# A change to a kernel

A Trainium2 kernel in Tile for eight cores. Each change is traced through the code before it is run; then its result is given, and at the end why.

## The inputs

From the reference program:

~~~python
D_MODEL = 1024
BATCH = 1
SEQ = 128
DEPTH = 1
DEC_BATCH = 1
DEC_SEQ = 512
PAST_LEN = 128
GRID_W = 64
N_FOUR_GROUPS = 4
FOUR_GROUP = 128
FOUR_W = N_FOUR_GROUPS * FOUR_GROUP
N_HEADS = 4
HEAD_K = 128
HEAD_V = 128
HGRN_K_W = N_HEADS * HEAD_K
HGRN_V_W = N_HEADS * HEAD_V
D_FF = 2816
CHUNK = 32
N_MOD = 9
EPS = 1e-6
IN_COLS = FOUR_W + 3 * HGRN_K_W + 2 * HGRN_V_W + 2 * D_MODEL
kernel_name = "hybrid_fnet_hgrn2_macaron_diffusion_step"
_drawn_inputs = setup_float32
def setup_float32(seed: int = 0) -> dict:
    key = jax.random.key(0)
    ks = jax.random.split(key, 17)
    n = jax.random.normal
    f32 = jnp.float32
    return {
        "x_prompt": n(ks[0], (BATCH, SEQ, D_MODEL), f32),
        "x_sample": n(ks[1], (DEC_BATCH, DEC_SEQ, D_MODEL), f32),
        "state_hgrn": 0.5 * n(ks[2], (DEC_BATCH, DEPTH, 2, N_HEADS, HEAD_K, HEAD_V), f32),
        "c": n(ks[3], (DEC_BATCH, D_MODEL), f32),
        "c_ctx": n(ks[4], (D_MODEL,), f32),
        "w_mod": 0.5 * D_MODEL ** -0.5 * n(ks[5], (DEPTH, D_MODEL, N_MOD * D_MODEL), f32),
        "b_mod": 0.01 * n(ks[6], (DEPTH, N_MOD * D_MODEL), f32),
        "norm_pre": 1.0 + 0.05 * n(ks[7], (DEPTH, 3, D_MODEL), f32),
        "norm_post": 1.0 + 0.05 * n(ks[8], (DEPTH, 3, D_MODEL), f32),
        "ffn_w_in": D_MODEL ** -0.5 * n(ks[9], (DEPTH, 2, D_MODEL, 2 * D_FF), f32),
        "ffn_w_out": D_FF ** -0.5 * n(ks[10], (DEPTH, 2, D_FF, D_MODEL), f32),
        "w_in": D_MODEL ** -0.5 * n(ks[11], (DEPTH, D_MODEL, IN_COLS), f32),
        "w_four": FOUR_W ** -0.5 * n(ks[12], (DEPTH, FOUR_W, D_MODEL), f32),
        "hgrn_gain": 1.0 + 0.05 * n(ks[13], (DEPTH, HGRN_V_W), f32),
        "w_hgrn": HGRN_V_W ** -0.5 * n(ks[14], (DEPTH, HGRN_V_W, D_MODEL), f32),
        "w_out": D_MODEL ** -0.5 * n(ks[15], (DEPTH, D_MODEL, D_MODEL), f32),
        "lb_logits": 0.5 * n(ks[16], (DEPTH + 1, 2, HGRN_K_W), f32),
    }
def setup_float32(seed=0):
    import zlib
    import numpy as np
    out = dict(_drawn_inputs(seed))
    spreads = {}
    factors = {'state_hgrn': 8.0, 'norm_post': 3.451, 'hgrn_gain': 6.248}
    for name, (base, spread) in spreads.items():
        noise = np.random.default_rng([zlib.crc32(name.encode()), seed]).standard_normal(out[name].shape)
        drawn = base * np.exp(spread * noise) if base else spread * noise
        out[name] = __import__('jax').numpy.asarray(drawn.astype(out[name].dtype))
    for name, factor in factors.items():
        out[name] = (out[name] * factor).astype(out[name].dtype)
    return out
def setup_inputs():
    return {k: jnp.asarray(v).astype(jnp.bfloat16) for k, v in setup_float32(0).items()}
~~~

## The kernel

This version passes the check below. Parts that the changes do not touch are left out, as marked.

~~~python
import numpy as np
import concourse.bass as bass
from concourse import mybir
AF = mybir.ActivationFunctionType
ALU = mybir.AluOpType
BF = mybir.dt.bfloat16
F32 = mybir.dt.float32
I32 = mybir.dt.int32
GROUPS = [list(range(8))]
D = 1024
KT = 8
FF = 352
HT = [(0, 128), (128, 128), (256, 96)]
EPS = 1e-6
LEVELS = (64, 32, 16)
RC, RR, RQ = -2.502279370065361, 1.2635614835234765, (-0.8379350324279482, 0.6923508244933989)
SHARE = {
    "W1": "W0", "hT30": "hT10", "hT31": "hT11", "Wm": "W0", "wo2": "wmB",
    "rcv0_01": "rcv0", "rcv1_01": "rcv1", "rcv0_11": "rcv2", "rcv1_11": "rcv3",
    "rcv0_02": "rcv0", "rcv1_02": "rcv1", "rcv0_12": "rcv2", "rcv1_12": "rcv3", "ya0": "wmB", "ya1": "W0",
    "th": "x00", "lf": "x01", "cc_": "x10", "ct": "x11", "dg0": "x02", "dg1": "x12", "gsnd": "snd0", "eq": "hT10", "ek": "hT11",
    "Dl0": "junk", "Dl1": "junk2", "Dl2": "xo", "ma0": "G1", "mb0": "A2", "ma1": "B2", "sall": "wq", "yr": "k2", "orc": "kf",
    "wmA": "am", "yo0": "xo", "yo1": "wz", "b30x": "b10x", "b31x": "b11x", "osnd": "Eq", "ysnd": "uT",
}
BLK = (0, 1, 3, 4)
def input_shard_spec():
    allax = ("core_a", "core_b", "hbm")
    return {
        "ffn_w_out": (None, None, allax, None),
        "state_hgrn": (None, None, "hbm", ("core_a", "core_b"), None, None),
        "lb_logits": (None, "hbm", ("core_a", "core_b")),
    }
def _tables():
# ... lines 34 to 43 left out
    for h in range(2):
        half = slice(64 * h, 64 * h + 64)
        ch[h, :, 64 * h:64 * h + 64] = cp[:, half] / 16
        ch[h, :, 128 + 64 * h:192 + 64 * h] = -sp[:, half] / 16
    masks = np.zeros((2, 128, 4, 128))
    s, t = np.meshgrid(np.arange(128), np.arange(128), indexing="ij")
    for li, L in enumerate(LEVELS):
        same = (s // (2 * L)) == (t // (2 * L))
# ... lines 52 to 60 left out
BLK = (0, 1, 3, 4)
class Plan:
    def __init__(self):
        self.ev, self.tasks, self.pe, self.dve, self.act, self.n = {}, [], 0.0, 0.0, 0.0, 0
        self.fill = None
    def spawn(self, gen, bias=0.0, at=0.0):
        self.n += 1
        t = {"g": gen, "ready": at, "bias": bias, "n": self.n, "want": None}
        self.tasks.append(t)
        self._next(t)
    def _next(self, t):
        try:
            w = next(t["g"])
            t["want"] = w if isinstance(w, str) else tuple(w) + (0, 0, 0, True, 0)[len(w):]
        except StopIteration:
            self.tasks.remove(t)
    def done(self, name, lat=0.0):
        self.ev[name] = self.now + lat
    def run(self):
        while self.tasks:
# ... lines 81 to 103 left out
            else:
                pe, lat, dve, wait, act = w
                end = st
                if pe:
# ... lines 108 to 115 left out
                if dve:
                    self.dve = max(self.dve, t0 if wait else st) + dve
                    if wait:
                        end = max(end, self.dve)
                t["ready"] = end + lat
            self.now = t["ready"]
            self._next(t)
def kernel(tc, ins, outs):
    with tc.manual_schedule():
        _kernel(tc, ins, outs)
def _kernel(tc, ins, outs):
# ... lines 127 to 139 left out
    V, A_, P_, T_ = nc.vector, nc.scalar, nc.gpsimd, nc.tensor
    plan = Plan()
# ... lines 142 to 144 left out
    with pool as sb, psb as pb, psd as pd:
        cnt = [0]
        def S(shape, dt=BF, name=None, tag=None, bufs=None):
            cnt[0] += 1
            nm = name or f"t{cnt[0]}"
            kw = {}
            if bufs is not None:
                kw["bufs"] = bufs
            return sb.tile(shape, dt, name=nm, tag=tag or SHARE.get(nm, nm), **kw)
        def big(dt=F32):
            cnt[0] += 1
            return pb.tile([128, 512 if dt == F32 else 1024], dt, name=f"big{cnt[0]}", tag="big")
        def mm(o, l, r, st, sp):
            T_.matmul(o, lhsT=l, rhs=r, start=st, stop=sp)
        def flat(t):
            return t[:].rearrange("p a b -> p (a b)")
        cspecs, copen, K = [], {}, {}
        def coll(name, shapes):
            cspecs.append((name, shapes))
        def cadvance():
            if not cspecs:
                copen.clear()
                return
            name, shapes = cspecs.pop(0)
            tiles = [S(sh, dt, nm) for sh, dt, nm in shapes]
            cm = tc.collective(replica_groups=GROUPS, shared_outs=[t[:] for t in tiles], sems=len(tiles))
            cc = cm.__enter__()
            copen.update(name=name, cm=cm, cc=cc, tiles=tiles, i=0, w=0, inc=[])
        def csend(name, src, pat, gather, wait=True):
            assert copen["name"] == name, (copen["name"], name)
            i, cc, tl = copen["i"], copen["cc"], copen["tiles"]
            kw = {"repeat" if gather else "rearrange": pat}
            inc = cc.remote_dma_broadcast_einops(tl[i][:], src, remote_sem=cc.sems[i], **kw)
            copen["inc"].append(inc)
            copen["i"] += 1
            if wait:
                cwait(name)
            return tl[i]
        def cwait(name):
            assert copen["name"] == name, (copen["name"], name)
            w, cc, tl = copen["w"], copen["cc"], copen["tiles"]
            cc.wait_inc(cc.sems[w], copen["inc"][w], acquire=[tl[w][:]])
            copen["w"] += 1
            if copen["w"] == len(tl):
                copen["cm"].__exit__(None, None, None)
                cadvance()
        coll("mA", [([128, 8, 4], F32, "mAe")])
        coll("mB", [([128, 8, 14], F32, "mBe")])
        for b in range(2):
            f_ = [([128, 8, 4, 40], BF, f"rcv{i}_{b}1") for i in range(2)]
            if b == 0:
                coll("f10", f_)
            else:
                coll("h20f11", [([128, 8, KT, 40], BF, "hT20")] + f_)
                coll("h21", [([128, 8, KT, 40], BF, "hT21")])
        coll("gab", [([128, 8, 2, 80], BF, "grc")])
        coll("y", [([128, 8, 80], BF, "yr")])
        coll("o", [([128, 8, 80], BF, "orc")])
        for b in range(2):
            coll(f"h3{b}", [([128, 8, KT, 40], BF, f"hT3{b}")])
        for b in range(2):
            coll(f"f2{b}", [([128, 8, 4, 40], BF, f"rcv{i}_{b}2") for i in range(2)])
            if b == 0:
                coll("kv", [([128, 8, 128], BF, "sall")])
        for b in range(2):
            coll(f"out{b}", [([40, 8, D], BF, f"ya{b}")])
        cadvance()
        onesd = S([128, 128], BF, "onesd")
        V.memset(onesd[:], 0.5 / D)
        warm = pd.tile([128, 512], F32, name="warm", tag="warm")
        def fill(n):
            for _ in range(n):
                mm(warm[:, 0:128], onesd[:], onesd[:], True, True)
        plan.fill = fill
        ld = nc.sync.dma_start
        ld2 = nc.scalar.dma_start
        rowsB = S([16, 128], BF, "rowsB")
        ident = S([128, 128], BF, "ident")
        rowsA = S([126, 128], BF, "rowsA")
        wmA = S([128, KT, 256], BF, "wmA")
# ... lines 225 to 243 left out
        def load_ffn(i, split, mid=lambda: None):
            src = ins["ffn_w_in"][0, i].rearrange("(k p) c -> p k c", p=128)
            W = K.pop("W2t") if i else S([128, 2 * KT * FF + 3 * D], BF, f"W{i}")
            wg = W[:, 0:KT * FF].rearrange("p (k c) -> p k c", k=KT)
            wu = W[:, KT * FF:2 * KT * FF].rearrange("p (k c) -> p k c", k=KT)
            wo = W[:, 2 * KT * FF:].rearrange("p (t c) -> p t c", t=3)
            n = KT // split
            def inp(j):
                ld(wg[:, n * j:n * j + n, :], src[:, n * j:n * j + n, bass.ds(pid * FF, FF)])
                ld(wu[:, n * j:n * j + n, :], src[:, n * j:n * j + n, bass.ds(pid * FF + 2816, FF)])
            inp(0)
            def rest():
                for j in range(1, split):
                    inp(j)
                mid()
                ld(wo[:, 0:2, :], ins["ffn_w_out"][0, i, 0:256, :].rearrange("(t p) c -> p t c", p=128))
                ld(wo[0:96, 2, :], ins["ffn_w_out"][0, i, 256:352, :])
            return (wg, wu, wo), rest
        def mid():
            for t in range(3):
                ld(xs[1, t][0][:], xs[1, t][1])
        W1, w1rest = load_ffn(0, 2, mid)
        def gate(t):
            P_.memset(t[0:1, 0, 0:1], 0.0)
# ... lines 268 to 289 left out
        def newton(u, n, nm, rows=128):
            y, a, h = (S([rows, n], F32, nm + c) for c in "yah")
            V.tensor_scalar(y[:].bitcast(I32), u.bitcast(I32), -0.5, float(0x5F3759DF - 0x400000), ALU.mult, ALU.add)
            V.tensor_tensor(a[:], y[:], y[:], op=ALU.mult)
            V.tensor_tensor(a[:], a[:], u, op=ALU.mult)
            V.scalar_tensor_tensor(out=h[:], in0=a[:], scalar=RQ[0], in1=a[:], op0=ALU.add, op1=ALU.mult)
            V.scalar_tensor_tensor(out=y[:], in0=a[:], scalar=RR, in1=y[:], op0=ALU.subtract, op1=ALU.mult)
            V.scalar_tensor_tensor(out=y[:], in0=h[:], scalar=RQ[1], in1=y[:], op0=ALU.add, op1=ALU.mult)
            return y
# ... lines 299 to 304 left out
        def mods(p, w, i):
            for k in range(KT):
                mm(p[:, 2 * i:2 * i + 2], w[:, k, 128 * i:128 * i + 128], cond[:, k, :], k == 0, k == KT - 1)
        def mods_send(p, nt, nm):
            own = S([128, nt * 2], F32, nm + "o")
            V.tensor_copy(own[:], p[:, 0:2 * nt])
            return csend(nm, own[:], "R p f -> S p R f", True)
        def mods2(ev, nt, base, nm):
            md = S([128, 8 * nt, 2], F32, nm + "m")
            V.tensor_tensor(md[:], ev[:].rearrange("p r (i t) -> p (r i) t", t=2),
                            prm[:, base:base + 8 * nt].unsqueeze(2).to_broadcast([128, 8 * nt, 2]), op=ALU.add)
            return md
        junk = S([128, D], BF, "junk")
        junk2 = S([128, D], BF, "junk2")
        def sumsq(b, t):
            x_, n = xs[b, t][0], 128 if t < 2 else 64
            if t == 1:
                V.scalar_tensor_tensor(out=junk2[0:n, :], in0=x_[:], scalar=1.0, in1=x_[:], op0=ALU.mult,
                                       op1=ALU.mult, accum_out=ssb[b][0:n, t:t + 1])
            else:
                A_.activation(junk[0:n, :], x_[:], AF.Square, accum_out=ssb[b][0:n, t:t + 1])
        def scale_x(b):
            u = S([128, 3], F32, f"su{b}")
            V.tensor_scalar(u[:], ssb[b][:], 0.5 / D, 0.5 * EPS, ALU.mult, ALU.add)
            r = newton(u[:], 3, f"rn{b}")
            for t in range(3):
                x_, n = xs[b, t][0], 128 if t < 2 else 64
                V.tensor_scalar(x_[:], x_[:], r[0:n, t:t + 1], RC, ALU.mult, ALU.mult)
# ... lines 333 to 340 left out
        xo = S([80, D], BF, "xo")
# ... lines 342 to 350 left out
        wz, wq, wv, wu_ = (S([128, KT, 128], BF, n_) for n_ in ("wz", "wq", "wv", "wu_"))
# ... lines 352 to 370 left out
        KORD = ((0, 0), (1, 0), (0, 1), (1, 1), (0, 2), (1, 2), (2, 0), (2, 1))
        def x_transposes(b, ks, pt, t):
            x_, n = xs[b, t][0], 128 if t < 2 else 64
            for j, k in enumerate(ks):
                T_.transpose(pt[:, 320 * j + 128 * t:320 * j + 128 * t + n], x_[:, 128 * k:128 * k + 128], ident[0:n, 0:n])
        def x_evac(b, k, pt, j):
            h = hT1[b]
            for ty, o, i_ in ((1, h[:, k, :, 0:32], pt[:, 320 * j:320 * j + 256].rearrange("p (a b) -> p a b", a=8)),
                              (0, h[:, k, :, 32:40], pt[:, 320 * j + 256:320 * j + 320].rearrange("p (a b) -> p a b", a=8))):
                if k not in K3[1]:
                    V.tensor_scalar(o, i_, a1[:, k, ty:ty + 1], sh1[:, k, ty:ty + 1], ALU.mult, ALU.add)
                else:
                    A_.activation(o, i_, AF.Identity, scale=a1[:, k, ty:ty + 1], bias=sh1[:, k, ty:ty + 1])
        fill(12)
        pts = [big(BF) for _ in K3]
        for t in range(3):
            for ks_, pt in zip(K3, pts):
# ... lines 388 to 390 left out
        def pre_coef(sc, i, nm):
            a = S([128, KT, 2], F32, nm)
            V.scalar_tensor_tensor(out=a[:], in0=sc, scalar=1.0,
                                   in1=prm[:, 72 + 8 * i:80 + 8 * i].unsqueeze(2).to_broadcast([128, KT, 2]),
                                   op0=ALU.add, op1=ALU.mult)
            return a
        a1 = pre_coef(sc1, 0, "a1")
        def h1cols(b):
            return lambda k: hT1[b][:, k, :, :].rearrange("p a b -> p (a b)")
        def f11_send(i, snd):
            pat = "R p S a f -> S p R a f"
            if i == 0:
                yield "h2s0"
                rcvs["f1", 1, 0] = csend("h20f11", snd[:], pat, False, wait=False)
                plan.done("f110s")
                yield "h20"
                cwait("h20f11")
                plan.done("f110", 3.4)
                plan.done("f110w")
            else:
                yield "f110w"
                yield (0, 1.0)
                rcvs["f1", 1, 1] = csend("h20f11", snd[:], pat, False)
                plan.done("f111", 2.4)
                gate(wu_)
                Wm = S([128, 2 * KT * FF + 3 * D], BF, "Wm")
                K["wlg"] = Wm[:, 0:4096].rearrange("p (k c) -> p k c", k=KT)
                K["ttok"] = [Wm[:, 4096 + 2048 * i:6144 + 2048 * i].rearrange("p (t c) -> p t c", t=2) for i in range(2)]
                ld(wu_[:], wi[:, :, bass.ds(head * 128, 128)])
                ld(wgab[:], wi[:, :, bass.ds(pid * 256 + 3072, 256)])
                ld(tch[:], d_ch[bass.ds(dr, 1), :, :].rearrange("a p c -> p (a c)"))
                ld(ttokp[:], d_tokp[:, :])
        def ffn_task(nm, b, mv, W, first=None, wait=None):
            wg, wu, wo = W
            hid, pend = [], []
            if wait:
                yield wait
            def flush():
                while pend:
                    pend.pop(0)()
            def silu(pg, m):
                sg = S([128, 320], BF, tag="sg", bufs=2)
                A_.activation(sg[0:m, :], pg[0:m, 0:320], AF.Silu)
                return sg
            def gate_up(pu, sg, t, m):
                hd = S([128, 320], BF, tag=f"hid{t}", bufs=2)
                V.tensor_tensor(hd[0:m, :], pu[0:m, 0:320], sg[0:m, :], op=ALU.mult)
                hid.append(hd)
# ... lines 439 to 487 left out
        def add_pieces(nm, b, p, i):
            r_ = rcvs[nm, b, i]
            for R in range(8):
                mm(p[:, 0:160], ident[:], r_[:, R, :, :].rearrange("p a f -> p (a f)"), R == 0, R == 7)
        def meansq(sq, n, w, on):
            pn = big()
            mm(pn[:, 0:w], eps1[:], one1[0:1, 0:w], True, False)
            mm(pn[:, 0:w], eps2[:], one1[0:1, 0:w], False, False)
            for k in range(n):
                mm(pn[:, 0:w], on[:], sq[:, k, :] if n > 1 else sq, False, k == n - 1)
            return pn
        def residual(p_fn, parts, x, G, nm, out, sq_done=lambda: None):
            sq = S([128, KT, 40], BF, tag="sq", bufs=2)
            mg = S([128, KT, 40], F32, tag="mg", bufs=2)
# ... lines 502 to 543 left out
        def mod(m):
            return K["mB"][:, 8 * (m - 2):8 * (m - 1), :]
        def expand(c, nm):
            e = S([128, KT, 40], F32, nm)
            P_.tensor_copy(e[:, :, 0:32], c[:, :, 1:2].to_broadcast([128, KT, 32]))
            P_.tensor_copy(e[:, :, 32:40], c[:, :, 0:1].to_broadcast([128, KT, 8]))
            K[nm] = e
        def post_coef(g, i, f, nm):
            a = S([128, KT, 2], F32, nm)
            V.scalar_tensor_tensor(out=a[:], in0=g, scalar=f,
                                   in1=prm[:, 96 + 8 * i:104 + 8 * i].unsqueeze(2).to_broadcast([128, KT, 2]),
                                   op0=ALU.mult, op1=ALU.mult)
            return a
        dd, omd, sgn, nsgn, ndd = (dirt[:, i:i + 1] for i in range(5))
# ... lines 558 to 562 left out
        def second_x_task():
            yield (0, 3.3)
            for n_, ks_ in enumerate(K3):
                yield (0.55, 0)
                pt = big(BF)
                for t in range(3):
                    x_transposes(1, ks_, pt, t)
                yield (0, 0.1)
                for j, k in enumerate(ks_):
                    yield (0, 0, 0 if n_ == 1 else 0.54, False)
                    x_evac(1, k, pt, j)
            plan.done("h1B", 1.0)
# ... lines 575 to 611 left out
        x1, h2, hT2 = [None, None], [None, None], [None, None]
        def pieces_fn(nm, b):
            def f(p, i):
                yield f"{nm}{b}{i}"
                yield (0.65, 0.2)
                add_pieces(nm, b, p, i)
            return f
        def bound1(b):
            o = [None]
            yield f"f1{b}1"
            yield "mB"
            yield from residual(pieces_fn("f1", b), 2, xT[:, :, 40 * b:40 * b + 40], K["G1"], f"b1{b}", o,
                                lambda: plan.done(f"b1{b}s"))
            x1[b] = o[0]
            yield from prenorm(x1[b], K["A2"], K["B2"], f"b1{b}p", o)
            h2[b] = o[0]
            yield (0, 0)
            pat = "R p a f -> S p R a f"
            if b == 0:
                hT2[b] = csend("h20f11", h2[b][:], pat, True, wait=False)
                plan.done("h2s0")
                sent = plan.now
                yield "f110s"
                cwait("h20f11")
                plan.ev["h20"] = sent + 2.8
            else:
                hT2[b] = csend("h21", h2[b][:], pat, True)
                plan.done("h21", 3.0)
            yield (0, 0.2)
            if b == 1:
                gate(K["wlg"])
                ld(K["wlg"], wi[:, :, 2560:3072])
                for i in range(2):
                    ld(K["ttok"][i], d_tok[256 * i:256 * i + 256, :].rearrange("(t p) c -> p t c", p=128))
                ld(wh[:], ins["w_hgrn"][0].rearrange("(k p) c -> p k c", p=128))
                for i in range(4):
                    ld(wo2[:, 2 * i:2 * i + 2, :], ins["w_out"][0].rearrange("(k p) c -> p k c", p=128)[:, 2 * i:2 * i + 2, :])
        th = S([128, 640], F32, "th")
        lf = S([128, 640], F32, "lf")
        qs = S([128, 640], BF, "qs")
        tq = S([128, 640], BF, "tq")
        ks = S([128, 640], BF, "ks")
        vT = S([128, 640], BF, "vT")
        uT = S([128, 640], BF, "uT")
        cc_ = S([128, 640], F32, "cc_")
        ct = S([128, 640], F32, "ct")
        vv = S([128, 640], BF, "vv")
        gsnd = S([128, 8, 2, 80], BF, "gsnd")
        def proj(w, b, out, act):
            p = big()
            out.append(p)
            h = hT2[b]
            s0, p0 = (0, 256) if b == 0 else (64, 0)
            yield (0.53, 0)
            for k in range(KT):
                if k == 4:
                    yield (0.8, 0, 0, True, act)
                mm(p[:, s0:s0 + 256], w[:, k, :], h[:, :, k, 0:32], k == 0, k == KT - 1)
            for k in range(KT):
                mm(p[:, p0:p0 + 64], w[:, k, :], h[:, :, k, 32:40], k == 0, k == KT - 1)
        def qs_task(b, p):
            yield (0, 0.6)
            yield (0, 0, 0.4)
            c = slice(320 * b, 320 * b + 320)
            V.scalar_tensor_tensor(out=qs[:, c], in0=tq[:, c], scalar=1.0, in1=p[:, 0:320], op0=ALU.add, op1=ALU.mult)
            plan.done(f"qs{b}")
        def ln_task(b):
            c = slice(320 * b, 320 * b + 320)
            if b == 0:
                yield "b11s"
            else:
                yield (0, 0.5)
            yield (0, 0.1, 0, True, 1.85)
            A_.activation(lf[:, c], th[:, c], AF.Ln, scale=hl[:, 0:1], bias=hl[:, 1:2])
            plan.done(f"lf{b}")
            plan.act += 1.28
        def inproj_task(b):
            yield f"h2{b}"
            c = slice(320 * b, 320 * b + 320)
            o = []
            yield from proj(wz, b, o, 0.32)
            A_.activation(th[:, c], o[-1][:, 0:320], AF.Tanh, scale=0.5)
            (V if b == 0 else P_).tensor_scalar(ks[:, c], th[:, c], hl[:, 2:3], hl[:, 0:1], ALU.mult, ALU.add)
            if b == 0:
                plan.dve += 0.36
            plan.spawn(ln_task(b), bias=1.0, at=plan.now)
            yield from proj(wq, b, o, 0.32)
            A_.activation(tq[:, c], o[-1][:, 0:320], AF.Tanh, scale=0.5)
            plan.spawn(qs_task(b, o[-1]), bias=0.5, at=plan.now)
            yield from proj(wv, b, o, 0.32)
            A_.copy(vT[:, c], o[-1][:, 0:320])
            plan.done(f"v{b}", 0.5)
            plan.done(f"vp{b}")
        def extra_task(b):
            yield f"vp{b}"
            c = slice(320 * b, 320 * b + 320)
            o = []
            yield from proj(wu_, b, o, 0.32)
            A_.copy(uT[:, c], o[-1][:, 0:320])
            plan.done(f"u{b}", 0.5)
            for i in range(2):
                yield (0.65, 0)
                p = big()
                for k in range(KT):
                    if k == 4:
                        yield (0.65, 0, 0, True, 0.32)
                    mm(p[:, 0:320], wgab[:, k, 128 * i:128 * i + 128], hT2[b][:, :, k, :], k == 0, k == KT - 1)
                tg = S([128, 320], F32, tag="tgab", bufs=2)
                A_.activation(tg[:], p[:, 0:320], AF.Tanh, scale=0.5)
                P_.tensor_scalar(gsnd[:, :, i, 40 * b:40 * b + 40], tg[:].rearrange("p (a b) -> p a b", a=8), 0.5, 0.5, ALU.mult, ALU.add)
            if b == 1:
                yield (0, 1.0)
                K["grc"] = csend("gab", gsnd[:], "R p S a f -> S p R a f", False)
                plan.done("gab", 2.5)
        def blk(t, b, lo=0, hi=640):
            return t[:, lo:hi].rearrange("p (n b) -> p n b", b=b)
        dce = S([128, 5], F32, "dce")
        dcm = S([128, 5], F32, "dcm")
        Eq = S([128, 640], BF, "Eq")
        Ek = S([128, 640], BF, "Ek")
        q2 = S([128, 640], BF, "q2")
        k2 = S([128, 640], BF, "k2")
        kf = S([128, 640], BF, "kf")
        kb = S([128, 640], BF, "kb")
        Aa = S([128, 4, 640], BF, "am")
        eq = S([128, 640], F32, "eq")
        ek = S([128, 640], F32, "ek")
        dec = S([128, 5], F32, "dec")
        GR = ((0, 256), (256, 640))
        def hgrn_task(g):
            lo, hi = GR[g]
            w = hi - lo
            nb = w // 128
            b0 = lo // 128
            c = slice(lo, hi)
            def bk(t, b):
                return t[:, 0:w].rearrange("p (n b) -> p n b", b=b)
            f = w / 256
            sub_eng = P_ if g == 1 else V
            yield f"lf{g}"
            yield (0, 0.1, 0.58 * f)
            V.tensor_tensor_scan(cc_[:, c], amask[:, c], lf[:, c], 0.0, ALU.mult, ALU.add)
            yield (0, 0.1, 0.4 * f)
            V.scalar_tensor_tensor(out=ct[:, c], in0=lf[:, c], scalar=ndd, in1=cc_[:, c], op0=ALU.mult, op1=ALU.add)
            Dl, El = [None] * 4, [None] * 4
            def level_sub(li):
                Dl[li] = S([128, 384], F32, tag=SHARE.get(f"Dl{li}", f"Dl{li}"))
                if li < 3:
                    L = LEVELS[li]
                    ref = blk(cc_, 2 * L, lo, hi)[:, :, L - 1:L].to_broadcast([128, w // (2 * L), 2 * L])
                    eng = sub_eng if li < 2 else V
                    eng.tensor_tensor(bk(Dl[li], 2 * L), blk(ct, 2 * L, lo, hi), ref, op=ALU.subtract)
                else:
                    ref = blk(cc_, 16, lo, hi)[:, :, 7:8].to_broadcast([128, w // 16, 16])
                    V.tensor_tensor(bk(Dl[li], 16), blk(ct, 16, lo, hi), ref, op=ALU.subtract)
                    V.tensor_scalar(Dl[li][:, 0:w], Dl[li][:, 0:w], 40.0, -40.0, ALU.min, ALU.max)
            def level_exp(li):
                E = S([128, 384], BF, tag="El", bufs=2)
                E2 = E
                if li < 3:
                    L = LEVELS[li]
                    A_.activation(bk(E, 2 * L)[:, :, 0:L], bk(Dl[li], 2 * L)[:, :, 0:L], AF.Exp, scale=-1.0)
                    A_.activation(bk(E, 2 * L)[:, :, L:], bk(Dl[li], 2 * L)[:, :, L:], AF.Exp)
                else:
                    A_.activation(E[:, 0:w], Dl[li][:, 0:w], AF.Exp, scale=sgn)
                    E2 = S([128, 384], BF, "El2")
                    A_.activation(E2[:, 0:w], Dl[li][:, 0:w], AF.Exp, scale=nsgn)
                El[li] = (E, E2)
            def level_mul(li):
                E, E2 = El[li]
                X = S([128, 384], BF, tag="Xl", bufs=2)
                Y = S([128, 384], BF, tag="Yl", bufs=2)
                V.tensor_tensor(X[:, 0:w], qs[:, c], E[:, 0:w], op=ALU.mult)
                V.tensor_tensor(Y[:, 0:w], ks[:, c], E2[:, 0:w], op=ALU.mult)
                return X, Y
            def level_mm(li, X, Y):
                pa = big()
                for n in range(nb):
                    mm(pa[:, 128 * n:128 * n + 128], Y[:, 128 * n:128 * n + 128], X[:, 128 * n:128 * n + 128], True, True)
                return pa
            def level_mask(li, pa):
                V.tensor_tensor(blk(Aa[:, li, :], 128, lo, hi), pa[:, 0:w].rearrange("p (n b) -> p n b", b=128),
                                maskt[:, li:li + 1, :].to_broadcast([128, nb, 128]), op=ALU.mult)
            if g == 1:
                level_sub(0)
                level_sub(1)
            yield (0, 0.1, 0.2 + 0.75 * f)
            nbb = lambda t: blk(t, 128, lo, hi)
            V.tensor_scalar(dce[:, b0:b0 + nb], nbb(cc_)[:, :, 127], dd, None, ALU.mult)
            V.tensor_scalar(dcm[:, b0:b0 + nb], nbb(cc_)[:, :, 127], omd, None, ALU.mult)
            V.scalar_tensor_tensor(out=nbb(eq), in0=nbb(ct), scalar=sgn,
                                   in1=dce[:, b0:b0 + nb].unsqueeze(2).to_broadcast([128, nb, 128]), op0=ALU.mult, op1=ALU.add)
            V.scalar_tensor_tensor(out=nbb(ek), in0=nbb(ct), scalar=nsgn,
                                   in1=dcm[:, b0:b0 + nb].unsqueeze(2).to_broadcast([128, nb, 128]), op0=ALU.mult, op1=ALU.add)
            yield (0, 0, 0, True, 0.1 + 0.6 * f)
            A_.activation(dec[:, b0:b0 + nb], nbb(cc_)[:, :, 127], AF.Exp)
            A_.activation(Ek[:, c], ek[:, c], AF.Exp)
            A_.activation(Eq[:, c], eq[:, c], AF.Exp)
            exp_done = plan.now
            if g == 0:
                for li in (0, 1):
                    yield (0, 0, 0.34 * f, False)
                    level_sub(li)
            yield (0, 0, 0.34 * f, False)
            level_sub(2)
            yield (0, 0, 0.6 * f, False)
            level_sub(3)
            yield (0, 0, 0, True, 0.4 * f)
            level_exp(0)
            yield f"qs{g}"
            yield f"v{g}"
            yield (0.2, 0, 0, True, 0.25 * f)
            pvt = big(BF)
            for n in range(nb):
                T_.transpose(pvt[:, 128 * n:128 * n + 128], vT[:, lo + 128 * n:lo + 128 * n + 128], ident[:])
            A_.copy(vv[:, c], pvt[:, 0:w])
            yield (0, 0.1, 0.42 * f)
            V.tensor_tensor(k2[:, c], ks[:, c], Ek[:, c], op=ALU.mult)
            V.tensor_tensor(q2[:, c], qs[:, c], Eq[:, c], op=ALU.mult)
            yield (0.2, 0.1)
            pk = big(BF)
            for n in range(nb):
                T_.transpose(pk[:, 128 * n:128 * n + 128], k2[:, lo + 128 * n:lo + 128 * n + 128], ident[:])
            yield (0, 0, 0, True, 1.1 * f)
            level_exp(1)
            A_.activation(kf[:, c], pk[:, 0:w], AF.Copy, scale=omd)
            A_.activation(kb[:, c], pk[:, 0:w], AF.Copy, scale=dd)
            if g == 1:
                V.tensor_copy(kf[:, 256:384], pk[:, 0:128])
            plan.done(f"kf{g}", 0.9)
            yield (0, 0.1, 0.42 * f)
            xy = level_mul(0)
            yield (0.2 * f, 0.2)
            pa = level_mm(0, *xy)
            for li in (1, 2, 3):
                yield (0, 0.1, 0.42 * f)
                xy = level_mul(li)
                if li < 3:
                    level_exp(li + 1)
                    plan.act += 0.4 * f
                yield (0, 0.0, 0.36 * f)
                level_mask(li - 1, pa)
# ... lines 854 to 858 left out
        def cols(t, n):
            return t[:, 128 * BLK[n]:128 * BLK[n] + 128]
        gg = {}
        def g_task(b):
            yield "v1"
            yield (0.9, 0)
            p = big()
            for i in range(4):
                for k in range(KT):
                    mm(p[:, 40 * i:40 * i + 40], K["wlg"][:, k, 128 * i:128 * i + 128], h2[b][:, k, :], k == 0, k == KT - 1)
            g_ = S([128, 160], F32, f"gg{b}")
            tg = S([128, 160], F32, f"tg{b}")
            A_.activation(tg[:], p[:, 0:160], AF.Tanh, scale=0.5)
            yield (0, 0.4)
            V.scalar_tensor_tensor(out=g_[:], in0=tg[:], scalar=1.0, in1=p[:, 0:160], op0=ALU.add, op1=ALU.mult)
            P_.tensor_tensor(g_[:].rearrange("p (a b) -> p a b", a=4), g_[:].rearrange("p (a b) -> p a b", a=4),
                             hgain[:].unsqueeze(2).to_broadcast([128, 4, 40]), op=ALU.mult)
            gg[b] = g_
        def state_task():
            yield "kf0"
            yield "kf1"
            yield (0.5, 0)
            pkv = big()
            for j in range(3):
                mm(pkv[:, 128 * j:128 * j + 128], cols(kf, j), cols(vv, j), True, False)
                mm(pkv[:, 128 * j:128 * j + 128], cols(kb, 3 - j), cols(vv, 3 - j), False, True)
            mm(pkv[:, 384:512], kf[:, 256:384], vv[:, 256:384], True, True)
            yield (0, 0.1, 0.4)
            dA = S([128, 5], F32, "dA")
            dB = S([128, 5], F32, "dB")
            V.tensor_scalar(dA[:], dec[:], omd, None, ALU.mult)
            V.tensor_scalar(dB[:], dec[:], dd, None, ALU.mult)
            for j in range(3):
                V.tensor_tensor(dA[:, BLK[j]:BLK[j] + 1], dA[:, BLK[j]:BLK[j] + 1], dB[:, BLK[3 - j]:BLK[3 - j] + 1], op=ALU.add)
            SA = S([128, 4, 128], BF, "SA")
            SB = S([128, 4, 128], BF, "SB")
            cur = st0
            for j in range(4):
                A_.activation(SA[:, j, :], cur[:], AF.Copy, scale=omd)
                V.tensor_scalar(SB[:, 3 - j, :], cur[:], dd, None, ALU.mult)
                if j < 3:
                    yield (0, 0.1, 0.26)
                    nx = S([128, 128], F32, f"st{j + 1}")
                    V.scalar_tensor_tensor(out=nx[:], in0=cur[:], scalar=dA[:, BLK[j]:BLK[j] + 1], in1=pkv[:, 128 * j:128 * j + 128],
                                           op0=ALU.mult, op1=ALU.add)
                    cur = nx
            sfin = S([128, 128], BF, "sfin")
            A_.copy(sfin[:], pkv[:, 384:512])
            K["sfin"], K["SA"], K["SB"] = sfin, SA, SB
            plan.done("state", 0.8)
        def kv_task():
            yield "f201"
            yield (0, -2.0)
            sall = csend("kv", K["sfin"][:], "R p f -> S p R f", True)
            plan.done("kvs", 0.0)
            yield (0, 3.0)
            for d_ in range(2):
                ld(outs[2][0, 0, d_].rearrange("h k v -> k h v"), sall[:, d_::2, :])
        def o_task():
            yield "state"
            yield "lv0"
            yield "lv1"
            po = [big(), big()]
            osnd = S([128, 8, 2, 40], BF, "osnd")
            for n in (0, 1, 2, 3, 4):
                yield (0.35, 0)
                pt_ = po[0] if n < 2 else po[1]
                o_ = pt_[:, 128 * n:128 * n + 128] if n < 2 else pt_[:, 128 * (n - 2):128 * (n - 2) + 128]
                cs = slice(128 * n, 128 * n + 128)
                if n != 2:
                    j = BLK.index(n)
                    mm(o_, K["SA"][:, j, :], q2[:, cs], True, False)
                    mm(o_, K["SB"][:, j, :], q2[:, cs], False, False)
                for li in range(4):
                    mm(o_, vv[:, cs], Aa[:, li, cs], n == 2 and li == 0, li == 3)
                if n == 1:
                    A_.mul(osnd[:, :, 0, 0:32], po[0][:, 0:256].rearrange("p (a b) -> p a b", a=8), 0.5)
                if n == 2:
                    A_.mul(osnd[:, :, :, 32:40].rearrange("p s b f -> p b s f"), po[1][:, 0:128].rearrange("p (b s f) -> p b s f", b=2, s=8), 0.5)
            A_.mul(osnd[:, :, 1, 0:32], po[1][:, 128:384].rearrange("p (a b) -> p a b", a=8), 0.5)
            yield "ys"
            yield (0, 0.3)
            K["orc"] = csend("o", osnd[:].rearrange("p s b f -> p s (b f)"), "R p S f -> S p R f", False)
            plan.done("os")
            K["W2t"] = S([128, 2 * KT * FF + 3 * D], BF, "W1")
            P_.memset(K["W2t"][0:1, 0:1], 0.0)
            K["W2"], w2rest = load_ffn(1, 2)
            w2rest()
            plan.done("o", 2.0)
        def four_task():
            yield "u0"
            yield "u1"
            PQ = S([128, 5, 256], BF, "PQ")
            for n0, n1 in ((0, 2), (2, 4), (4, 5)):
                yield (0.25, 0)
                pp = big()
                for n in range(n0, n1):
                    mm(pp[:, 256 * (n - n0):256 * (n - n0) + 256], uT[:, 128 * n:128 * n + 128], tch[:], True, True)
                A_.copy(PQ[:, n0:n1, :].rearrange("p a b -> p (a b)"), pp[:, 0:256 * (n1 - n0)])
            yield (0, 1.5)
            py, pyp = big(), big()
            yield (1.0, 0)
            for n in range(4):
                q_ = PQ[:, BLK[n], :]
                mm(py[:, 0:512], q_[:, 0:128], K["ttok"][n // 2][:, n % 2, 0:512], n == 0, False)
                mm(py[:, 0:512], q_[:, 128:256], K["ttok"][n // 2][:, n % 2, 512:1024], False, n == 3)
                if n == 1:
                    yield (1.2, 0)
            mm(pyp[:, 0:128], PQ[:, 2, 0:128], ttokp[:, 0:128], True, False)
            mm(pyp[:, 0:128], PQ[:, 2, 128:256], ttokp[:, 128:256], False, True)
            yield (0, 0)
            ysnd = S([128, 8, 2, 40], BF, "ysnd")
            A_.copy(ysnd[:, :, :, 0:32].rearrange("p s b f -> p b s f"), py[:, 0:512].rearrange("p (b s f) -> p b s f", b=2, s=8))
            A_.copy(ysnd[:, :, :, 32:40].rearrange("p s b f -> p b s f"), pyp[:, 0:128].rearrange("p (b s f) -> p b s f", b=2, s=8))
            yield "gab"
            yield (0, -2.0)
            K["yr"] = csend("y", ysnd[:].rearrange("p s b f -> p s (b f)"), "R p S f -> S p R f", False)
            plan.done("ys", 0.0)
            yield (0, 2.0)
            plan.done("y", 0)
        x2, hT3 = [None, None], [None, None]
        ma = {}
        def fl(ap):
            return ap.rearrange("p r i f -> p (r i) f")
        def v40(p):
            return p[:, 0:320].rearrange("p (a b) -> p a b", b=40)
        def brancha_task(b):
            yield "y"
            yield "gab"
            yield "os"
            p = big()
            for k in range(KT):
                if k % 2 == 0:
                    yield (0.5, 0)
                for r in range(8):
                    mm(p[:, 40 * k:40 * k + 40], wf[:, r // 2, 128 * k:128 * k + 128], K["yr"][:, r, 40 * b:40 * b + 40], r == 0, r == 7)
            yield (0, 0, 0.4)
            m_ = S([128, KT, 40], F32, f"ma{b}")
            V.tensor_tensor(m_[:], v40(p), fl(K["grc"][:, 0:4, :, 40 * b:40 * b + 40]), op=ALU.mult)
            ma[b] = m_
            plan.done(f"ba{b}", 0.3)
        def front_task():
            yield "o"
            yield (0, 0, 0.45)
            os_ = S([128, 4, 80], F32, "os_")
            ov = K["orc"][:].rearrange("p (h d) f -> p h d f", d=2)
            V.tensor_tensor(os_[:], ov[:, :, 0, :], ov[:, :, 1, :], op=ALU.add)
            osq = S([128, 4, 80], BF, "osq")
# ... lines 1007 to 1041 left out
            V.tensor_tensor(m_[:], v40(p), fl(K["grc"][:, 4:8, :, 40 * b:40 * b + 40]), op=ALU.mult)
# ... lines 1043 to 1048 left out
            def p_fn(p, i):
                yield (0.85, 0.2)
                for kk in range(4):
                    k = 4 * i + kk
                    for r in range(KT):
                        mm(p[:, 40 * kk:40 * kk + 40], wo2[:, r, 128 * k:128 * k + 128], mg_[:, r, :], r == 0, r == KT - 1)
# ... lines 1055 to 1064 left out
        def ffn2_task(b):
            yield f"h3{b}"
            yield from ffn_task("f2", b, lambda k: hT3[b][:, :, k, :], K["W2"])
        def final_task(b):
            yield f"f2{b}1"
            o = [None]
            yield from residual(pieces_fn("f2", b), 2, x2[b][:], K["G3"], f"b3{b}", o)
            x3b = S([128, KT, 40], BF, f"x3b{b}")
            A_.copy(x3b[:], o[0][:])
            yield (0, 0.4)
            yield (0.5, 0, 0.35)
            pt3 = big(BF)
            for k in range(KT):
                T_.transpose(pt3[0:40, 128 * k:128 * k + 128], x3b[:, k, :], ident[:])
            yo = S([40, D], BF, f"yo{b}")
            V.tensor_copy(yo[:, 0:512], pt3[0:40, 0:512])
            A_.copy(yo[:, 512:1024], pt3[0:40, 512:1024])
            yield "f2s"
            yield (0, 0)
            ya = csend(f"out{b}", yo[:], "R p f -> S p R f", True)
            ld(outs[1][0, 256 * b:256 * b + 256, :].rearrange("(r p) c -> p r c", p=32), ya[0:32, :, :])
            ld(outs[0][0, 64 * b:64 * b + 64, :].rearrange("(r p) c -> p r c", p=8), ya[32:40, :, :])
        plan.spawn(ffn_task("f1", 0, h1cols(0), W1, first=accA), bias=0.3)
        plan.spawn(second_x_task(), bias=0.8)
        plan.spawn(modsB_task(), bias=0.8)
        plan.spawn(bound1(0), bias=0.5)
        plan.spawn(ffn_task("f1", 1, h1cols(1), W1, wait="h1B"), bias=0.2)
        plan.spawn(bound1(1), bias=1.5)
        plan.spawn(inproj_task(0), bias=0.1)
        plan.spawn(hgrn_task(0), bias=0.7)
        plan.spawn(inproj_task(1), bias=0.5)
        plan.spawn(hgrn_task(1), bias=0.6)
        plan.spawn(state_task(), bias=0.4)
        plan.spawn(extra_task(0))
        plan.spawn(extra_task(1))
        plan.spawn(g_task(0))
        plan.spawn(g_task(1))
        plan.spawn(four_task(), bias=0.1)
        plan.spawn(kv_task())
        plan.spawn(o_task(), bias=0.5)
        for b in range(2):
            plan.spawn(brancha_task(b))
        plan.spawn(front_task(), bias=0.6)
        for b in range(2):
            plan.spawn(merge_task(b), bias=0.5 - 0.5 * b)
        for b in range(2):
            plan.spawn(ffn2_task(b))
        for b in range(2):
            plan.spawn(final_task(b), bias=0.5)
        plan.run()
~~~

## The check

Each version is built for the chip and then run in the instruction-level simulator with its race detector on. The run must end, and the outputs must be finite and agree with the reference within bounds. A version can fail by a data race, a semaphore race, a deadlock, NaN or inf, wrong values, a read of memory that it has not written, or a refusal by the build. The simulator fills memory that was never written with NaN and refuses most reads of bytes that still belong to an earlier tile. Tile gives a tile its slot at its first write; tiles of one tag take their slots in the order in which the code first writes them, while other ready work may be reordered; a deadlock over slots is found when the kernel is built.

## Change 1, to the kernel above

~~~diff
--- before.py
+++ after.py
@@ -19,7 +19,7 @@
     "rcv0_01": "rcv0", "rcv1_01": "rcv1", "rcv0_11": "rcv2", "rcv1_11": "rcv3",
     "rcv0_02": "rcv0", "rcv1_02": "rcv1", "rcv0_12": "rcv2", "rcv1_12": "rcv3", "ya0": "wmB", "ya1": "W0",
     "th": "x00", "lf": "x01", "cc_": "x10", "ct": "x11", "dg0": "x02", "dg1": "x12", "gsnd": "snd0", "eq": "hT10", "ek": "hT11",
-    "Dl0": "junk", "Dl1": "junk2", "Dl2": "xo", "ma0": "G1", "mb0": "A2", "ma1": "B2", "sall": "wq", "yr": "k2", "orc": "kf",
+    "Dl0": "junk", "Dl1": "junk2", "Dl2": "xo", "ma0": "G1", "mb0": "A2", "ma1": "B2", "sall": "wq", "yr": "rcv0", "orc": "rcv1",
     "wmA": "am", "yo0": "xo", "yo1": "wz", "b30x": "b10x", "b31x": "b11x", "osnd": "Eq", "ysnd": "uT",
 }
 BLK = (0, 1, 3, 4)
@@ -197,9 +197,7 @@
             else:
                 coll("h20f11", [([128, 8, KT, 40], BF, "hT20")] + f_)
                 coll("h21", [([128, 8, KT, 40], BF, "hT21")])
-        coll("gab", [([128, 8, 2, 80], BF, "grc")])
-        coll("y", [([128, 8, 80], BF, "yr")])
-        coll("o", [([128, 8, 80], BF, "orc")])
+        coll("gyo", [([128, 8, 2, 80], BF, "grc"), ([128, 8, 80], BF, "yr"), ([128, 8, 80], BF, "orc")])
         for b in range(2):
             coll(f"h3{b}", [([128, 8, KT, 40], BF, f"hT3{b}")])
         for b in range(2):
@@ -405,13 +403,13 @@
                 plan.done("f110s")
                 yield "h20"
                 cwait("h20f11")
-                plan.done("f110", 3.4)
+                plan.done("f110", 0.8)
                 plan.done("f110w")
             else:
                 yield "f110w"
                 yield (0, 1.0)
                 rcvs["f1", 1, 1] = csend("h20f11", snd[:], pat, False)
-                plan.done("f111", 2.4)
+                plan.done("f111", 0.7)
                 gate(wu_)
                 Wm = S([128, 2 * KT * FF + 3 * D], BF, "Wm")
                 K["wlg"] = Wm[:, 0:4096].rearrange("p (k c) -> p k c", k=KT)
@@ -635,8 +633,12 @@
                 cwait("h20f11")
                 plan.ev["h20"] = sent + 2.8
             else:
-                hT2[b] = csend("h21", h2[b][:], pat, True)
-                plan.done("h21", 3.0)
+                hT2[b] = csend("h21", h2[b][:], pat, True, wait=False)
+                plan.done("h21s")
+                sent = plan.now
+                yield "h21w"
+                cwait("h21")
+                plan.ev["h21"] = sent + 3.0
             yield (0, 0.2)
             if b == 1:
                 gate(K["wlg"])
@@ -670,9 +672,11 @@
             for k in range(KT):
                 mm(p[:, p0:p0 + 64], w[:, k, :], h[:, :, k, 32:40], k == 0, k == KT - 1)
         def qs_task(b, p):
-            yield (0, 0.6)
+            yield (0, 0.2)
+            yield (0, 0.1, 0, True, 0.32)
+            c = slice(320 * b, 320 * b + 320)
+            A_.activation(tq[:, c], p[:, 0:320], AF.Tanh, scale=0.5)
             yield (0, 0, 0.4)
-            c = slice(320 * b, 320 * b + 320)
             V.scalar_tensor_tensor(out=qs[:, c], in0=tq[:, c], scalar=1.0, in1=p[:, 0:320], op0=ALU.add, op1=ALU.mult)
             plan.done(f"qs{b}")
         def ln_task(b):
@@ -695,8 +699,7 @@
             if b == 0:
                 plan.dve += 0.36
             plan.spawn(ln_task(b), bias=1.0, at=plan.now)
-            yield from proj(wq, b, o, 0.32)
-            A_.activation(tq[:, c], o[-1][:, 0:320], AF.Tanh, scale=0.5)
+            yield from proj(wq, b, o, 0)
             plan.spawn(qs_task(b, o[-1]), bias=0.5, at=plan.now)
             yield from proj(wv, b, o, 0.32)
             A_.copy(vT[:, c], o[-1][:, 0:320])
@@ -721,8 +724,8 @@
                 P_.tensor_scalar(gsnd[:, :, i, 40 * b:40 * b + 40], tg[:].rearrange("p (a b) -> p a b", a=8), 0.5, 0.5, ALU.mult, ALU.add)
             if b == 1:
                 yield (0, 1.0)
-                K["grc"] = csend("gab", gsnd[:], "R p S a f -> S p R a f", False)
-                plan.done("gab", 2.5)
+                K["grc"] = csend("gyo", gsnd[:], "R p S a f -> S p R a f", False, wait=False)
+                plan.done("gab")
         def blk(t, b, lo=0, hi=640):
             return t[:, lo:hi].rearrange("p (n b) -> p n b", b=b)
         dce = S([128, 5], F32, "dce")
@@ -738,6 +741,15 @@
         ek = S([128, 640], F32, "ek")
         dec = S([128, 5], F32, "dec")
         GR = ((0, 256), (256, 640))
+        def vt_task(g):
+            lo, hi = GR[g]
+            yield f"v{g}"
+            yield (0.2, 0, 0, True, 0.3)
+            pvt = big(BF)
+            for n in range((hi - lo) // 128):
+                T_.transpose(pvt[:, 128 * n:128 * n + 128], vT[:, lo + 128 * n:lo + 128 * n + 128], ident[:])
+            A_.copy(vv[:, lo:hi], pvt[:, 0:hi - lo])
+            plan.done(f"vv{g}", 0.5)
         def hgrn_task(g):
             lo, hi = GR[g]
             w = hi - lo
@@ -747,7 +759,6 @@
             def bk(t, b):
                 return t[:, 0:w].rearrange("p (n b) -> p n b", b=b)
             f = w / 256
-            sub_eng = P_ if g == 1 else V
             yield f"lf{g}"
             yield (0, 0.1, 0.58 * f)
             V.tensor_tensor_scan(cc_[:, c], amask[:, c], lf[:, c], 0.0, ALU.mult, ALU.add)
@@ -759,7 +770,7 @@
                 if li < 3:
                     L = LEVELS[li]
                     ref = blk(cc_, 2 * L, lo, hi)[:, :, L - 1:L].to_broadcast([128, w // (2 * L), 2 * L])
-                    eng = sub_eng if li < 2 else V
+                    eng = P_ if li < 2 or g == 0 else V
                     eng.tensor_tensor(bk(Dl[li], 2 * L), blk(ct, 2 * L, lo, hi), ref, op=ALU.subtract)
                 else:
                     ref = blk(cc_, 16, lo, hi)[:, :, 7:8].to_broadcast([128, w // 16, 16])
@@ -782,7 +793,7 @@
                 X = S([128, 384], BF, tag="Xl", bufs=2)
                 Y = S([128, 384], BF, tag="Yl", bufs=2)
                 V.tensor_tensor(X[:, 0:w], qs[:, c], E[:, 0:w], op=ALU.mult)
-                V.tensor_tensor(Y[:, 0:w], ks[:, c], E2[:, 0:w], op=ALU.mult)
+                (P_ if g == 0 or li < 2 else V).tensor_tensor(Y[:, 0:w], ks[:, c], E2[:, 0:w], op=ALU.mult)
                 return X, Y
             def level_mm(li, X, Y):
                 pa = big()
@@ -792,9 +803,12 @@
             def level_mask(li, pa):
                 V.tensor_tensor(blk(Aa[:, li, :], 128, lo, hi), pa[:, 0:w].rearrange("p (n b) -> p n b", b=128),
                                 maskt[:, li:li + 1, :].to_broadcast([128, nb, 128]), op=ALU.mult)
-            if g == 1:
-                level_sub(0)
-                level_sub(1)
+            if g == 0:
+                yield "h21s"
+            for li in range(3 if g == 0 else 2):
+                level_sub(li)
+            if g == 0:
+                plan.done("h21w")
             yield (0, 0.1, 0.2 + 0.75 * f)
             nbb = lambda t: blk(t, 128, lo, hi)
             V.tensor_scalar(dce[:, b0:b0 + nb], nbb(cc_)[:, :, 127], dd, None, ALU.mult)
@@ -808,23 +822,14 @@
             A_.activation(Ek[:, c], ek[:, c], AF.Exp)
             A_.activation(Eq[:, c], eq[:, c], AF.Exp)
             exp_done = plan.now
-            if g == 0:
-                for li in (0, 1):
-                    yield (0, 0, 0.34 * f, False)
-                    level_sub(li)
-            yield (0, 0, 0.34 * f, False)
-            level_sub(2)
+            if g == 1:
+                yield (0, 0, 0.34 * f, False)
+                level_sub(2)
             yield (0, 0, 0.6 * f, False)
             level_sub(3)
             yield (0, 0, 0, True, 0.4 * f)
             level_exp(0)
             yield f"qs{g}"
-            yield f"v{g}"
-            yield (0.2, 0, 0, True, 0.25 * f)
-            pvt = big(BF)
-            for n in range(nb):
-                T_.transpose(pvt[:, 128 * n:128 * n + 128], vT[:, lo + 128 * n:lo + 128 * n + 128], ident[:])
-            A_.copy(vv[:, c], pvt[:, 0:w])
             yield (0, 0.1, 0.42 * f)
             V.tensor_tensor(k2[:, c], ks[:, c], Ek[:, c], op=ALU.mult)
             V.tensor_tensor(q2[:, c], qs[:, c], Eq[:, c], op=ALU.mult)
@@ -839,12 +844,12 @@
             if g == 1:
                 V.tensor_copy(kf[:, 256:384], pk[:, 0:128])
             plan.done(f"kf{g}", 0.9)
-            yield (0, 0.1, 0.42 * f)
+            yield (0, 0.3, 0.21 * f)
             xy = level_mul(0)
             yield (0.2 * f, 0.2)
             pa = level_mm(0, *xy)
             for li in (1, 2, 3):
-                yield (0, 0.1, 0.42 * f)
+                yield (0, 0.1, 0.21 * f if g == 0 or li < 2 else 0.42 * f)
                 xy = level_mul(li)
                 if li < 3:
                     level_exp(li + 1)
@@ -877,6 +882,8 @@
         def state_task():
             yield "kf0"
             yield "kf1"
+            yield "vv0"
+            yield "vv1"
             yield (0.5, 0)
             pkv = big()
             for j in range(3):
@@ -895,7 +902,7 @@
             cur = st0
             for j in range(4):
                 A_.activation(SA[:, j, :], cur[:], AF.Copy, scale=omd)
-                V.tensor_scalar(SB[:, 3 - j, :], cur[:], dd, None, ALU.mult)
+                P_.tensor_scalar(SB[:, 3 - j, :], cur[:], dd, None, ALU.mult)
                 if j < 3:
                     yield (0, 0.1, 0.26)
                     nx = S([128, 128], F32, f"st{j + 1}")
@@ -938,8 +945,11 @@
             A_.mul(osnd[:, :, 1, 0:32], po[1][:, 128:384].rearrange("p (a b) -> p a b", a=8), 0.5)
             yield "ys"
             yield (0, 0.3)
-            K["orc"] = csend("o", osnd[:].rearrange("p s b f -> p s (b f)"), "R p S f -> S p R f", False)
-            plan.done("os")
+            K["orc"] = csend("gyo", osnd[:].rearrange("p s b f -> p s (b f)"), "R p S f -> S p R f", False, wait=False)
+            cwait("gyo")
+            cwait("gyo")
+            plan.done("os", 0.3)
+            cwait("gyo")
             K["W2t"] = S([128, 2 * KT * FF + 3 * D], BF, "W1")
             P_.memset(K["W2t"][0:1, 0:1], 0.0)
             K["W2"], w2rest = load_ffn(1, 2)
@@ -971,11 +981,8 @@
             A_.copy(ysnd[:, :, :, 0:32].rearrange("p s b f -> p b s f"), py[:, 0:512].rearrange("p (b s f) -> p b s f", b=2, s=8))
             A_.copy(ysnd[:, :, :, 32:40].rearrange("p s b f -> p b s f"), pyp[:, 0:128].rearrange("p (b s f) -> p b s f", b=2, s=8))
             yield "gab"
-            yield (0, -2.0)
-            K["yr"] = csend("y", ysnd[:].rearrange("p s b f -> p s (b f)"), "R p S f -> S p R f", False)
+            K["yr"] = csend("gyo", ysnd[:].rearrange("p s b f -> p s (b f)"), "R p S f -> S p R f", False, wait=False)
             plan.done("ys", 0.0)
-            yield (0, 2.0)
-            plan.done("y", 0)
         x2, hT3 = [None, None], [None, None]
         ma = {}
         def fl(ap):
@@ -983,8 +990,6 @@
         def v40(p):
             return p[:, 0:320].rearrange("p (a b) -> p a b", b=40)
         def brancha_task(b):
-            yield "y"
-            yield "gab"
             yield "os"
             p = big()
             for k in range(KT):
@@ -1092,6 +1097,8 @@
         plan.spawn(bound1(1), bias=1.5)
         plan.spawn(inproj_task(0), bias=0.1)
         plan.spawn(hgrn_task(0), bias=0.7)
+        plan.spawn(vt_task(0))
+        plan.spawn(vt_task(1))
         plan.spawn(inproj_task(1), bias=0.5)
         plan.spawn(hgrn_task(1), bias=0.6)
         plan.spawn(state_task(), bias=0.4)
~~~

### Trace

1. Hunks in order.
- SHARE: `yr` goes from the tag of `k2` to `rcv0`, `orc` from `kf` to `rcv1`.
- `coll`: `gab`, `y`, `o` become one `gyo` with three outputs and three semaphores.
- `f110`, `f111`: planner latencies only.
- `bound1(1)`: the `h21` send is split from its wait, around new events `h21s` and `h21w`.
- `qs_task`/`inproj_task`: the `tq` Tanh moves into `qs_task`.
- `extra_task`, `four_task`, `o_task`: three sends without waits, then three `cwait("gyo")`.
- `vt_task`: takes over the `vv` transposes; `state_task` waits on `vv0`, `vv1`.
- `level_sub`, `level_mul`, `SB`: some operations move from VectorE to GpSimd.
- Group 0 now does subs 0 to 2 early, after `h21s`.
- `brancha_task` drops its waits on `y` and `gab`.

2. Slots of `yr` and `orc`. `rcv0_01` is [128,8,4,40] bf16, 2560 bytes per partition; `yr` is [128,8,80], 1280 bytes, so it fits, as does `orc`. The order on tag `rcv0` is `rcv0_01` (opened by `f10`), `yr` (`gyo`), `rcv0_02` (`f20`). The f1 batch 1 pieces use `rcv2` and `rcv3`. Can `gyo` open while `rcv0_01` is still to be read? `gyo` opens in `cadvance` when `cwait("h21")` finishes the list of `h21`. The readers of `rcv0_01` and `rcv1_01` are `add_pieces("f1", 0, ...)` in `bound1(0)`, traced before `h2[0]` is sent, hence long before `h21`. At the other end, `f20` opens only after `h31`; `h30` and `h31` need the merged branches, which read `yr` through `ma[b]` and `orc` through `front_task`. Had `yr` stayed on `k2`, the earlier opening would have come before `k2` was written; the moved tags answer that.

3. Order of sends and waits in `gyo`. `csend` takes index `i` from `copen`, so the order must be grc, yr, orc. `extra_task(1)` sends first (`i=0`) and then calls `plan.done("gab")`. `four_task` has `yield "gab"` before its send (`i=1`) and then marks `ys`. `o_task` has `yield "ys"` before its send (`i=2`). So tiles and patterns match: [128,8,2,80] with the five-axis pattern, then two [128,8,80]. The waits go w=0,1,2 on `cc.sems[0]`, `[1]`, `[2]`, each with its own `copen["inc"][w]`. One semaphore per transfer: no wait can be met by a different send. At w=3 `__exit__` runs and `h30` opens. `copen["name"]` is `gyo` at the first send, because `extra_task(1)` needs `vp1`, which needs `h21`, which is set after `cwait("h21")`.

4. Is data read before its wait? `brancha_task` now waits only for `os`. `plan.done("os", 0.3)` follows two `cwait("gyo")`, which acquire `grc` and `yr`. The third wait is in the same stretch, without a yield between. `front_task` reads `K["orc"]` after `o`, set later still. `K["grc"]` in the merge is reached with `ma` and `orc`; the merge's leading lines are left out. Every printed read stands behind its acquire.

5. Could the planner wait for ever at `h21s`/`h21w`? `hgrn_task(0)` waits for `lf0`, from `ln_task(0)` behind `b11s`, which `bound1(1)` marks in its residual, before its send. `bound1(1)` then sends, marks `h21s`, and yields `h21w`. `hgrn_task(0)` wakes, does three subs and marks `h21w`. Then `cwait("h21")` is traced. Nothing in `hgrn_task(0)` up to there needs `h21` data. `plan.ev["h21"] = sent + 3.0` is set after the wait, as `h20` already is. At run time the GpSimd subs need `cc_` and `ct` from VectorE, which come from batch 0 only. No circle, and all cores follow the same order.

6. GpSimd operands. `level_sub` reads `ct`, `cc_` and writes `Dl`, all SBUF. `Y` multiplies `ks` by `E2`, both SBUF bf16. `SB` reads `st0` or `nx` (both in SBUF) with the pointer `dd` from `dirt`. None is PSUM; the Trainium skill says GpSimd cannot touch PSUM, and `nx`, the operation reading `pkv`, remains on `V`. Dependencies across engines are given by the tracked tiles.

7. Slots of `Dl`, `El`, `Xl`, `Yl`. `Dl0` to `Dl2` are 384 F32, 1536 bytes, in slots of 2048. Their previous users are `junk`, `junk2` and `xo`: `junk` and `junk2` are only written, in the input norm (`sumsq`), before the residual; the uses of `xo` are left out. Group 0 still writes each before group 1: its three subs precede `h21w`, while `lf1` needs `h21`. Could group 1's sub 0 or 1 on GpSimd block a multiply of group 0 that frees it? `Dl0` and `Dl1` are freed by `level_exp(0)` and `level_exp(1)` on ScalarE; the exps of levels 0 and 1 fill the two `El` slots and need no multiply first. `level_exp(2)` needs the level 0 multiply, but group 1's sub 2 comes later, on VectorE, where it was. `Dl2` and `El` reuse across groups depends on planner timing: group 0 has at least the 3.0 of `h21`, a projection and the 1.85 Ln as head start. Part of `run` is left out, so this stays a residual risk, not a finding.

8. `tq` and PSUM. `qs_task` writes `tq[:, c]` by ScalarE from `p`, then VectorE reads `tq` and `p`. The `tq` dependency orders the two PSUM reads. The bank was already held until that VectorE read, so the lifetime grows little. `c` is now defined before its use. `proj(..., 0)` only passes a zero duration.

9. `vv`. `vt_task(0)` covers columns 0:256, written by `v0`; `vt_task(1)` covers 256:640, of which 256:320 come from `v0` and the rest from `v1`, which follows. Together all 640 columns are written. Readers: `state_task` waits for `vv0` and `vv1`; `o_task` waits for `state`. `hgrn_task` itself reads no `vv` in its printed lines.

10. Send sources. `gsnd` (tag `snd0`), `ysnd` (tag `uT`) and `osnd` (tag `Eq`) keep their places. `uT` is last read by the `PQ` matmuls and `Eq` by `q2`, both earlier. All three sends are traced before any f2 work can write `snd0`.

11. Weighing. No certain fault is found. The riskiest new access is the arrival of `yr` and `orc` in `rcv0` and `rcv1`; it is closed by the early `add_pieces` reads and by `f20` opening after `h31`. What remains is a slot inversion from changed planner times among `El`, `Dl2` or the `big` banks, which the build would report as a deadlock. The forecast is a pass.

Verdict before the run: it passes the check (chance of passing: 80 in 100).

### Result

The version passed the check.

## Why change 1 passed

A near version deadlocked:

~~~text
concourse.bass_interp.DeadlockException: Deadlock detected!
Tile k2_433 (needed by I-1147, InstTensorTensor from kernel.py::834) is waiting for a slot of tag 'k2' (without tag= or offset=, a tile's tag is its name) of pool 'sb' (bufs=1); all of that tag's slots are held by yr_1096.
If the tiles on a line above must be live at the same time, raise bufs= for their tag or give some of them another tag.
Core 0, ins I-1148, InstTensorTensor from kernel.py::835 deadlocked waiting for instruction I-1147, InstTensorTensor from kernel.py::834 to start in instruction I-1148
[cut]
~~~

From that version to this one:

~~~diff
--- before.py
+++ after.py
@@ -20,5 +20,5 @@
     "rcv0_02": "rcv0", "rcv1_02": "rcv1", "rcv0_12": "rcv2", "rcv1_12": "rcv3", "ya0": "wmB", "ya1": "W0",
     "th": "x00", "lf": "x01", "cc_": "x10", "ct": "x11", "dg0": "x02", "dg1": "x12", "gsnd": "snd0", "eq": "hT10", "ek": "hT11",
-    "Dl0": "junk", "Dl1": "junk2", "Dl2": "xo", "ma0": "G1", "mb0": "A2", "ma1": "B2", "sall": "wq", "yr": "k2", "orc": "kf",
+    "Dl0": "junk", "Dl1": "junk2", "Dl2": "xo", "ma0": "G1", "mb0": "A2", "ma1": "B2", "sall": "wq", "yr": "rcv0", "orc": "rcv1",
     "wmA": "am", "yo0": "xo", "yo1": "wz", "b30x": "b10x", "b31x": "b11x", "osnd": "Eq", "ysnd": "uT",
 }
~~~

The place most likely to break is the slot of `yr`. `cadvance` opens a collective with all its tiles at once, and in the new list `gyo` opens inside `cwait("h21")`, right after `h21w`. At that point `hgrn_task(0)` has traced its three early subs but not its write of `k2`. So `yr` is placed before `k2`.

The line that keeps it right is the `SHARE` entry `"yr": "rcv0", "orc": "rcv1"`. The earlier tiles of those tags, `rcv0_01` and `rcv1_01`, have their last printed reads in `add_pieces("f1", 0, ...)`, before `h2[0]` is sent. The next ones, for `f20`, open only after `h31`.

The near version kept `"yr": "k2"`. Its message names the pair: `k2_433` waits for a slot of tag `k2` (bufs=1) held by `yr_1096`. `yr` is released only after the branch reads in `brancha_task`, which the planner traces only after `os`; `os` is marked in `o_task`, which waits for `state` and so for `kf`, made from `k2`. The transposes of `k2` thus stand ahead of the branch matmuls on TensorE. `orc` on `kf` would likely close the same circle; the message does not name it.

In the kernel before the change, `y` opened only after `cwait("gab")` in `extra_task(1)`, and that build passed, so `k2` was placed first there. The rule, that tiles of a tag take its slot in the order of first writes, comes from the check; the pair comes from the message.

On a chip. No chip run of this version is shown, and a pass in the simulator leaves that open.

The trace in hindsight. The forecast was right. Step 2 decided it: it foresaw that, had `yr` stayed on `k2`, "the earlier opening would have come before `k2` was written", which is the near version's deadlock. Step 6 places `st0` in SBUF, although its allocation is left out. Steps 7 and 10 rest partly on left-out code: the earlier uses of `xo`, and the writers of `snd0`. Steps 7 and 11 left the planner's order open for `El`, `Dl2` and the `big` banks; the pass settles that no slot deadlock arises in this build. The `h21s`/`h21w` exchange of step 5 also ran to its end.

To carry over. When several collectives are merged into one, all receive tiles are placed at its opening. Check for each that the earlier tiles of its tag are written and read before that point, and that none is first written afterwards by work that its own release depends on.
